# A change to a kernel

A Trainium2 kernel in raw Bass. Each change is traced through the code before it is run; then its result is given, and at the end why.

## The inputs

From the reference program:

~~~python
D_MODEL = 1024
BATCH = 1
SEQ = 1024
DEPTH = 1
CHUNK = 64
Q_BLOCK = 128
HEAD_DIM = 64
SB_HEADS = 8
SW_HEADS = 8
SW_KV_HEADS = 2
SW_GROUP = SW_HEADS // SW_KV_HEADS
SB_WIDTH = SB_HEADS * HEAD_DIM
SW_WIDTH = SW_HEADS * HEAD_DIM
SW_KV_WIDTH = SW_KV_HEADS * HEAD_DIM
MIX_WIDTH = SB_WIDTH + SW_WIDTH
IN_WIDTH = 3 * SB_WIDTH + SW_WIDTH + 2 * SW_KV_WIDTH
IN_SPLITS = [SB_WIDTH, 2 * SB_WIDTH, 3 * SB_WIDTH, 3 * SB_WIDTH + SW_WIDTH,
             3 * SB_WIDTH + SW_WIDTH + SW_KV_WIDTH]
WINDOW = 128
WINDOW_CHUNKS = WINDOW // CHUNK
KV_SPAN = 2 * Q_BLOCK
N_BUCKETS = 32
MAX_DISTANCE = 128
N_EXPERTS = 32
TOP_K = 4
D_FF = 1024
SWIGLU_LIMIT = 7.0
SWIGLU_ALPHA = 1.702
MOE_BLOCK = 128
RMS_EPS = 1e-5
kernel_name = "hybrid_stickbreak_swa_sinks_moe_block"
_drawn_inputs = setup_inputs
def setup_inputs(seed: int = 0) -> dict:
    key = jax.random.key(seed)
    ks = jax.random.split(key, 20)
    f32 = jnp.float32
    n = lambda k, shape, s: (jax.random.normal(k, shape, f32) * s)
    return {
        "x": n(ks[0], (BATCH, SEQ, D_MODEL), 1.0),
        "attn_norm": 1.0 + n(ks[1], (DEPTH, D_MODEL), 0.05),
        "w_in": n(ks[2], (DEPTH, D_MODEL, IN_WIDTH), D_MODEL ** -0.5),
        "b_in": n(ks[3], (DEPTH, IN_WIDTH), 0.02),
        "sb_out_norm": 1.0 + n(ks[4], (DEPTH, SB_WIDTH), 0.05),
        "sw_out_norm": 1.0 + n(ks[5], (DEPTH, SW_WIDTH), 0.05),
        "sinks": n(ks[6], (DEPTH, SW_HEADS), 0.5),
        "rel_bias_table": n(ks[7], (N_BUCKETS, SW_HEADS), 0.5),
        "w_out": n(ks[8], (DEPTH, MIX_WIDTH, D_MODEL), MIX_WIDTH ** -0.5),
        "b_out": n(ks[9], (DEPTH, D_MODEL), 0.02),
        "ffn_norm": 1.0 + n(ks[10], (DEPTH, D_MODEL), 0.05),
        "w_router": n(ks[11], (DEPTH, D_MODEL, N_EXPERTS), D_MODEL ** -0.5),
        "b_router": n(ks[12], (DEPTH, N_EXPERTS), 0.01),
        "w_gate_up": n(ks[13], (DEPTH, N_EXPERTS, D_MODEL, 2 * D_FF), D_MODEL ** -0.5),
        "b_gate_up": n(ks[14], (DEPTH, N_EXPERTS, 2 * D_FF), 0.02),
        "w_down": n(ks[15], (DEPTH, N_EXPERTS, D_FF, D_MODEL), D_FF ** -0.5),
        "b_down": n(ks[16], (DEPTH, N_EXPERTS, D_MODEL), 0.02),
        "final_norm": 1.0 + n(ks[17], (D_MODEL,), 0.05),
    }
def setup_inputs(seed=0):
    import zlib
    import numpy as np
    out = dict(_drawn_inputs(seed))
    spreads = {}
    factors = {'sinks': 6.489, 'b_gate_up': 6.841, 'b_down': 7.836}
    for name, (base, spread) in spreads.items():
        noise = np.random.default_rng([zlib.crc32(name.encode()), seed]).standard_normal(out[name].shape)
        drawn = base * np.exp(spread * noise) if base else spread * noise
        out[name] = __import__('jax').numpy.asarray(drawn.astype(out[name].dtype))
    for name, factor in factors.items():
        out[name] = (out[name] * factor).astype(out[name].dtype)
    return out
~~~

## The kernel

This version passes the check below. Parts that the changes do not touch are left out, as marked.

~~~python
from contextlib import ExitStack
import numpy as np
import concourse.bass as bass
from concourse import mybir
ALU = mybir.AluOpType
ACT = mybir.ActivationFunctionType
AX = mybir.AxisListType
F32 = mybir.dt.float32
F32R = mybir.dt.float32r
BF16 = mybir.dt.bfloat16
I32 = mybir.dt.int32
U32 = mybir.dt.uint32
P = 128
D = 1024
S = 1024
KT = D // P
NT = S // P
HD = 64
NH = 8
FF = 1024
# ... lines 21 to 23 left out
EXTRA = 64
ITEM = P + EXTRA
N_OVER = S * TOPK // (ITEM + 1) + 1
MAX_ITEMS = NE + N_OVER
# ... lines 28 to 30 left out
SPAN = 2 * P
# ... lines 32 to 34 left out
QK_CHUNKS, V_CHUNKS = 13, 5
CHUNKS = QK_CHUNKS + V_CHUNKS
W_SLOTS = 4
PAIRS = NH // 2
ORDER = (0, 4, 13, 1, 5, 14, 12, 2, 6, 15, 17, 3, 7, 16, 8, 9, 10, 11)
PAIR_CHUNKS = (3, 6, 10, 14)
FIRST, AHEAD = 3, (4, 4, 4, 3)
V_ORDER = (13, 14, 15, 17, 16)
HALF = 512
UNITS, RING = 3 * KT, 5
PARTS = (4, 2)
BAND = NH // 2
MIX_TURN = 2 * BAND
LAST = BAND * (NT - 1) + 20
SLOTS = (S // ITEM) * ITEM + ITEM
# ... lines 50 to 52 left out
C_ID, C_CAUSAL, C_TRI = 0, P, 2 * P
# ... lines 54 to 62 left out
def program(nc, x, attn_norm, w_in, b_in, sb_out_norm, sw_out_norm, sinks, rel_bias_table, w_out, b_out,
# ... lines 64 to 73 left out
    with ExitStack() as ctx:
# ... lines 75 to 89 left out
        ident_b = keep("ident_b", [P, P], BF16)
        causal_b = keep("causal_b", [P, P], BF16)
# ... lines 92 to 113 left out
        def kb(name, shape, dtype, k):
            return at(name, shape, dtype, k * KB)
        hT_high = kb("hT_high", [P, KT, S], F32R, 18)
        hT_low = kb("hT_low", [P, KT, S], F32R, 50)
        w_st = kb("w_st", [P, W_SLOTS, KT, P], F32, 82)
        in_high = kb("in_high", [P, 2, KT, P], F32R, 98)
        in_low = kb("in_low", [P, 2, KT, P], F32R, 106)
        qk_pair = kb("qk_pair", [P, 2, 2, S], F32, 114)
        qk_sw = kb("qk_sw", [P, 5, S], F32, 130)
# ... lines 123 to 131 stand in the diff
        onehot = kb("onehot", [NE, REL], F32, 174)
        rel_tab = kb("rel_tab", [NE, NH], F32, 176)
        rel_row = kb("rel_row", [NH, REL], F32, 177)
        inb_rows = kb("inb_rows", [CHUNKS, P], F32, 179)
        xt = kb("xt", [P, 3, D], F32, 190)
        attn_bc = kb("attn_bc", [P, D], F32, 202)
        swbias = kb("swbias", [P, NH, SPAN], F32, 114)
        x2 = kb("x2", [P, 2, D], F32, 122)
        tD = kb("tD", [P, 2, 4, P], F32, 150)
        tC = kb("tC", [P, 2, 2 * SPAN], F32, 162)
        mix_high = kb("mix_high", [P, 2, KT, P], F32R, 166)
        mix_low = kb("mix_low", [P, 2, KT, P], F32R, 174)
        o_row = kb("o_row", [P, 2, 2, 512], F32, 182)
        wo_high = kb("wo_high", [P, KT, D], F32R, 18)
# ... lines 146 to 179 left out
        GT = at("GT", [NE, S], F32, Y + 4 * KB)
# ... lines 181 to 193 left out
        bank = ctx.enter_context(nc.psum_tensor("bank", [P, 8, 512], F32))
        ident = cst[:, C_ID:C_ID + P]
# ... lines 196 to 231 left out
        v_done, o_kept = sem("v_done"), sem("o_kept")
        proj_ready, proj_done = sem("proj_ready"), sem("proj_done")
        bias_ready = sem("bias_ready")
        z_ready, ln_done, sum_done = sem("z_ready"), sem("ln_done"), sem("sum_done")
        logw_ready, w_ready = sem("logw_ready"), sem("w_ready")
        wt_psum, wt_done, o_done = sem("wt_psum"), sem("wt_done"), sem("o_done")
# ... lines 238 to 259 left out
            sem("over_half"), sem("over_psum"), sem("over_gate"), sem("over_sig"), sem("over_act"))
        overT_psum, overT_ready, over_down = sem("overT_psum"), sem("overT_ready"), sem("over_down")
        y_ready = sem("y_ready")
        act_passed, dve_passed, pe_passed, sp_passed, pool_passed = (
# ... lines 264 to 272 stand in the diff
            return SB + BAND * i + BAND - 1
# ... lines 274 to 315 stand in the diff
        def v_half(n):
            c = ORDER[n // 2]
            return 2 * V_ORDER.index(c) + n % 2 if c >= QK_CHUNKS else None
# ... lines 319 to 349 stand in the diff
            if u >= RING:
                return u + 1
            return max(k for k in range(UNITS) if k % RING == u) + 1 - UNITS + RING
        def over_view(parts):
            if parts == 4:
# ... lines 355 to 358 left out
        def _(sp):
            def load_chunk(at):
# ... lines 361 to 363 left out
                if 8 <= c < 12:
                    for half in range(2):
                        c0 = 1536 + HD * (c - 8 + 4 * half)
                        sp.dma_start(w_st[:, slot, :, HD * half:HD * half + HD],
                                     w_in[:, c0:c0 + HD].rearrange("(k p) f -> p k f", p=P)).then_inc(d_w[slot], 16)
                    return
                c0 = {12: 2048, 17: 2176}.get(c, 128 * c if c < 8 else 1024 + 128 * (c - 13))
# ... lines 371 to 410 left out
            sp.wait_ge(z_ready, 3 * SB // PAIRS)
# ... lines 412 to 417 left out
            def load_gu(e, s):
                h, k = s // 4, 2 * (s % 4)
                for g in range(2):
                    c0 = FF * g + HALF * h
# ... lines 422 to 426 left out
            def load_slots(n, e, first):
                def words(rows, k, m, at, word):
                    sp.dma_start(slot_in[rows:rows + m, bass.ds(8 * n + (8 + 2 * k), 2)],
                                 slots[e, bass.ds(first + at, m), word:word + 2]).then_inc(d_slot, 16)
# ... lines 431 to 435 left out
            sp.wait_ge(z_ready, SB)
# ... lines 437 to 507 left out
        def _(pool):
# ... lines 509 to 572 left out
            def add_rows(src, k, parts):
                pool.indirect_dma_start(acc_dram.rearrange("r (q d) -> (r q) d", q=parts), bass.IndirectOffsetOnAxis(
                    ap=scat_idx[:, k:k + 1].bitcast(U32), axis=0), src[:, 0:D // parts], None,
                    compute_op=ALU.add).then_inc(d_scatter, 16)
# ... lines 577 to 629 left out
        def _(pe):
            pe.wait_ge(d_const, 16)
            for t in range(NT):
                pe.wait_ge(xn_done, t + 1)
                for g in range(2):
# ... lines 635 to 637 left out
                    for b in range(4):
                        k = 4 * g + b
                        mm = pe.transpose(bank[:, 4 + n % 2, P * b:P * b + P], xn[:, t % 2, P * k:P * k + P], ident)
                    mm.then_inc(xnT_ready, 1)
# ... lines 642 to 647 left out
            def project_steps(begin, end):
                for step in range(begin, end):
                    c, half, r = step // (2 * HALF_STEPS), step // HALF_STEPS % 2, step % HALF_STEPS
                    n, k = 2 * c + half, r // 3
                    if r == 0:
# ... lines 653 to 657 left out
                        if n >= 1 + early:
                            pe.wait_ge(proj_done, n - early)
                    w_h, w_l = in_high[:, c % 2, k, :], in_low[:, c % 2, k, :]
                    cols = slice(512 * half, 512 * half + 512)
                    a, b = ((w_h, hT_high), (w_l, hT_high), (w_h, hT_low))[r % 3]
                    mm = pe.matmul(bank[:, proj_bank(n), :], a, b[:, k, cols], start=(r == 0), stop=(r == HALF_STEPS - 1))
                    if r == HALF_STEPS - 1:
                        mm.then_inc(proj_ready, 1)
            def wait_group(g):
                if g >= 2:
                    key = groups[g - 2][0]
                    n = sum(is_mix(x[0]) == is_mix(key) for x in groups[:g - 1])
                    if is_mix(key):
                        pe.wait_ge(mix_split, n)
# ... lines 672 to 700 stand in the diff
                    rows = slice(HD * (h // 2), HD * (h // 2) + HD)
                    for a in range(2):
                        mm = pe.matmul(out_z[:, n * a:n * a + n], qk_sw[rows, 2 * (h % 2) + a, i * P:i * P + P],
# ... lines 704 to 727 stand in the diff
                            mm = pe.matmul(bank[:, 6, c0:c0 + HD], tD[:, u % 2, n * a + b, :],
# ... lines 729 to 744 stand in the diff
                    if t == 0:
                        pe.wait_ge(wo_split, KT)
                        pe.wait_ge(logw_ready, SB)
                    else:
                        pe.wait_ge(x2_ready, t)
                for step in steps:
                    k, half = step // 2, step % 2
                    cols = slice(512 * half, 512 * half + 512)
                    m_h, m_l = mix_high[:, t % 2, k, :], mix_low[:, t % 2, k, :]
                    for a, b, first, last in ((m_h, wo_high, k == 0, False), (m_h, wo_low, False, False),
                                              (m_l, wo_high, False, k == KT - 1)):
                        mm = pe.matmul(bank[:, 2 + half, :], a, b[:, k, cols], start=first, stop=last)
                if steps[-1] == 2 * KT - 1:
                    mm.then_inc(op_ready, 1)
            def turn_h2(t, g):
# ... lines 760 to 767 left out
                for b in range(4):
                    k = 4 * g + b
                    mm = pe.transpose(bank[:, 7, P * b:P * b + P], h2[:, P * k:P * k + P], ident)
                mm.then_inc(h2T_psum, 1)
            def router(t):
                pe.wait_ge(h2T_ready, 2 * t + 2)
                for k in range(KT):
                    mm = pe.matmul(bank[:, 7, 0:3 * NE], h2T[:, k, :], wrt[:, k:k + 3, :].rearrange("p k e -> p (k e)"),
                                   start=(k == 0), stop=(k == KT - 1))
                mm.then_inc(lg_ready, 1)
            def ranks(t):
# ... lines 779 to 782 left out
                pe.transpose(bank[0:NE, 7, 2 * P:3 * P], gates[:, t, :], ident).then_inc(rank_ready, 1)
# ... lines 784 to 792 left out
            def after_values(step):
# ... lines 794 to 799 left out
                t = tile_at(step, 9)
                if t is not None:
                    project(t, range(4))
                t = tile_at(step, 17)
                if t is not None:
                    router(t)
                t = tile_at(step, 19)
                if t is not None:
                    ranks(t)
            project_steps(0, 2 * FIRST * HALF_STEPS)
            for n in range(2 * FIRST):
                if v_half(n) is not None:
# ... lines 812 to 819 stand in the diff
                    turn(("v", m))
                if u < SB:
                    project_steps(filled, fill_end[u])
                    filled = fill_end[u]
                else:
                    before_turn(u - SB)
# ... lines 826 to 828 left out
                if u >= SB:
                    after_values(u - SB)
# ... lines 831 to 835 left out
            for s in range(NT):
                mm = pe.matmul(bank[:, 6, 0:NE], ones_b[:], mask_b[:, s, :], start=(s == 0), stop=(s == NT - 1))
            mm.then_inc(rank_ready, 1)
            def turn_rows(n):
                pe.wait_ge(d_gather, 16 * n + 16)
                for b in range(2):
                    for kk in range(4):
                        k = 4 * b + kk
                        mm = pe.transpose(bank[:, 1 + 2 * b, P * kk:P * kk + P], xg[:, 0, P * k:P * k + P], ident)
                    mm.then_inc(xT_psum, 1)
            def turn_extra_rows(n, n_tok):
                with pe.If(n_tok > P):
                    pe.wait_ge(d_gather_over, 16 * n + 16)
                    pe.sem_inc(pe_passed, 1)
                    for k in range(KT):
                        mm = pe.transpose(bank[:, 0, EXTRA * k:EXTRA * k + EXTRA], xg[0:EXTRA, 1, P * k:P * k + P],
                                          cst[0:EXTRA, C_ID:C_ID + EXTRA])
                    mm.then_inc(xo_psum, 1)
# ... lines 854 to 856 left out
            def expert_bias(i, h):
# ... lines 858 to 861 left out
                for g in range(2):
                    c0 = FF * g + HALF * h
                    pe.matmul(bank[:, 2 * h + g, :], pick[:], bias_hl[:, c0:c0 + HALF], start=True, stop=False)
            def hidden(i, h, ks):
                for k in ks:
                    u = KT * h + k
                    pe.wait_ge(split_ready, UNITS * i + u + 1)
                    for g in range(2):
                        w_h = w_high[:, u % RING, HALF * g:HALF * g + HALF]
                        w_l = w_low[:, u % RING, HALF * g:HALF * g + HALF]
                        for a, b, last in ((x_high, w_h, False), (x_high, w_l, False), (x_low, w_h, k == KT - 1)):
                            mm = pe.matmul(bank[:, 2 * h + g, :], a[:, k, :], b, start=False, stop=last)
                    mm.then_inc(unit_used, 1)
            def turn_hidden(i, h):
                pe.wait_ge(act_ready, 2 * i + h + 1)
                for b in range(4):
                    mm = pe.transpose(bank[:, 2 * h, P * b:P * b + P], p_t[h][:, P * b:P * b + P], ident)
                mm.then_inc(actT_psum, 1)
            def down(i, js):
                for j in js:
# ... lines 882 to 887 left out
                    for half in range(2):
                        w_h = w_high[:, u % RING, HALF * half:HALF * half + HALF]
                        w_l = w_low[:, u % RING, HALF * half:HALF * half + HALF]
                        for a, b, first, last in ((act_high, w_h, j == 0, False), (act_high, w_l, False, False),
                                                  (act_low, w_h, False, j == FT - 1)):
                            mm = pe.matmul(bank[:, 4 + half, :], a[:, j, :], b, start=first, stop=last)
                    mm.then_inc(unit_used, 1)
            pick_f, bias_f = pick[:].bitcast(F32), bias_hl[:].bitcast(F32)
            def over_hidden(i, h, parts):
# ... lines 897 to 904 left out
                mm.then_inc((over_half, over_psum)[h], 1)
            def turn_over(i, parts):
# ... lines 907 to 909 left out
                mm.then_inc(overT_psum, 1)
            def over_out(i, parts):
# ... lines 912 to 919 left out
                mm.then_inc(over_down, 1)
# ... lines 921 to 972 left out
            for t in range(NT):
# ... lines 974 to 977 left out
                for half in range(2):
                    mm = pe.matmul(bank[:, 2 * (t % 4) + half, :], GT[:, P * t:P * t + P],
                                   bdown[:, 512 * half:512 * half + 512], start=True, stop=True)
                mm.then_inc(fb_ready, 1)
        @block.scalar
        def _(act):
            steps = [0]
            def chain(ins):
                steps[0] += 1
                ins.then_inc(act_step, 1)
                act.wait_ge(act_step, steps[0])
# ... lines 989 to 996 left out
            def in_high_part(c):
                act.wait_ge(d_w[c % W_SLOTS], 16 * sum(2 if 8 <= ORDER[k] < 12 else 1 for k in range(c % W_SLOTS, c + 1, W_SLOTS)))
# ... lines 999 to 1001 left out
            def projected(n):
                c, half = ORDER[n // 2], n % 2
                act.wait_ge(proj_ready, n + 1)
                m = v_half(n)
                if m is not None:
                    if m >= 2:
                        act.wait_ge(wt_psum, groups_through(("v", m - 2)))
                    dst = v_t[:, m % 2]
                else:
# ... lines 1011 to 1017 stand in the diff
                    dst = dst[:, 512 * half:512 * half + 512]
                query = c < 4 or 8 <= c < 12
                act.activation(dst, bank[:, proj_bank(n), :], ACT.Identity, bias=in_bias[:, c:c + 1],
                               scale=HD ** -0.5 if query else 1.0).then_inc(proj_done, 1)
# ... lines 1022 to 1043 stand in the diff
            square(0)
            square(1)
            for t in range(NT):
                if t + 2 < NT:
                    square(t + 2)
# ... lines 1049 to 1055 left out
            act.wait_ge(setup_done, 2)
            for n in range(2 * FIRST):
                projected(n)
            for n in range(2 * FIRST):
# ... lines 1060 to 1080 stand in the diff
                                             accum_out=row_sum[:, i % 2, c:c + 1])
                    chain(ins)
                    act.sem_inc(w_ready, 1)
            def mix_square(i, part):
                n = 2 * i + part
                if part:
# ... lines 1087 to 1093 stand in the diff
                chain(act.activation(junk[:, 0:512], src, ACT.Square, accum_out=col(24 + n)))
                act.sem_inc(mix_ssq, 1)
            def sink_term(i):
                act.wait_ge(es_in, i + 1)
                act.activation(sw_den[:, 1], sw_den[:, 0], ACT.Exp).then_inc(es_done, 1)
            for u in range(SB + 2):
                if u < SB:
# ... lines 1101 to 1103 left out
                if 1 <= u <= SB:
# ... lines 1105 to 1122 left out
            def mix_high_part(t, part):
                g = first_group[("mix", t, part)]
                act.wait_ge(wt_psum, g + 1)
# ... lines 1126 to 1172 left out
            def over_slots(n, e, first):
                word = 2
                for k, parts in enumerate(PARTS):
                    m = P // parts
                    for q in range(parts):
                        act.dma_start(slot_in[m * q:m * q + m, bass.ds(8 * n + (12 + 2 * k), 2)],
                                      slots[e, bass.ds(first + P, m), word:word + 2]).then_inc(d_over_slot, 16)
# ... lines 1180 to 1268 left out
            with act.Fori(0, n_items) as i:
# ... lines 1270 to 1292 left out
                first = act.value_load(item_tab[0:1, bass.ds(i + (2 * MAX_ITEMS + 1), 1)], min_val=0, max_val=SLOTS - ITEM)
# ... lines 1294 to 1297 left out
            for t in range(NT):
# ... lines 1299 to 1301 left out
                act.wait_ge(act_step, steps[0])
                act.sem_inc(fin_ssq, 1)
        @block.vector
        def _(dve):
            steps = [0]
            def chain(ins):
                steps[0] += 1
                ins.then_inc(dve_step, 1)
                dve.wait_ge(dve_step, steps[0])
# ... lines 1311 to 1316 left out
            def variance(ssq, n, width, dst, src, done):
                dve.wait_ge(ssq, n)
                dve.tensor_scalar(dst, src, 1.0 / width, EPS, ALU.mult, ALU.add).then_inc(done, 1)
            dve.wait_ge(d_attn, 16)
            variance(ssq_done, 1, D, col(8), col(0), var_done)
            def hT_low_part(t):
                for g in range(2):
                    dve.wait_ge(hT_high_done, 2 * t + g + 1)
                    ks, cols = slice(4 * g, 4 * g + 4), slice(P * t, P * t + P)
                    dve.tensor_tensor(hT_low[:, ks, cols], bank[:, 4 + g, :].rearrange("p (k t) -> p k t", k=4),
                                      hT_high[:, ks, cols], ALU.subtract).then_inc(hT_done, 1)
# ... lines 1328 to 1348 left out
            dve.tensor_scalar(in_bias[:, 0:4], in_bias[:, 0:4], HD ** -0.5, None, ALU.mult)
            chain(dve.tensor_scalar(in_bias[:, 8:12], in_bias[:, 8:12], HD ** -0.5, None, ALU.mult))
# ... lines 1351 to 1355 left out
            index_words = record[:].rearrange("p t k (w g) -> p t k w g", g=2)[:, :, :, 0:IDX_WORDS, 0]
            token_rows = cst[:, C_ROWS:C_ROWS + NT * IDX_WORDS].rearrange("p (t w) -> p t w", t=NT)
            for k in range(TOPK):
                chain(dve.tensor_copy(index_words[:, :, k, :], token_rows))
# ... lines 1360 to 1381 stand in the diff
                    dve.wait_ge(v_done, 2 * V_CHUNKS)
                if u >= SB + 2:
                    dve.wait_ge(wt_psum, groups_through(u - 2))
                for a in range(2):
                    h, cols = 2 * j + a, slice(n * a, n * a + n)
                    ins = dve.tensor_tensor_reduce(tC[:, u % 2, cols], z(u)[:, cols], swbias[:, h, SPAN - n:SPAN], 1.0,
                                                   sinks_bc[:, h:h + 1], ALU.add, ALU.max, neg_max[:, i % 2, h:h + 1])
                chain(ins)
                m = neg_max[:, i % 2, 2 * j:2 * j + 2]
                dve.tensor_scalar(m, m, -1.0, None, ALU.mult).then_inc(logw_ready, 1)
            def sw_sinks(i):
                dve.wait_ge(logw_ready, sw_last(i) + 1)
                dve.tensor_tensor(sw_den[:, 0], sinks_bc[:], neg_max[:, i % 2], ALU.add).then_inc(es_in, 1)
            def sw_rows(i):
# ... lines 1396 to 1399 left out
                dve.wait_ge(o_done, sw_last(i) + 1)
                if i >= 2:
                    dve.wait_ge(wt_psum, groups_through(("mix", i - 2, 1)))
# ... lines 1403 to 1406 left out
            def mix_variance(i, part):
                n = 2 * i + part
                variance(mix_ssq, n + 1, 512, col(24 + n), col(24 + n), mix_var)
            def mix_rows(i, part):
                n = 2 * i + part
# ... lines 1412 to 1414 left out
                if i >= 2 and part == 0:
                    dve.wait_ge(wt_psum, groups_through(("mix", i - 2, 0)))
                src = o_row[:, i % 2, 1] if part else o_sb[:, i]
                dve.scalar_tensor_tensor(o_row[:, i % 2, part], src, col(40 + n), mix_bc[:, part],
                                         ALU.mult, ALU.mult).then_inc(mix_ready, 1)
            for u in range(SB):
                for n in halves_at.get(u - 2, ()):
# ... lines 1422 to 1429 stand in the diff
                rows = x2[:, t % 2].rearrange("p (h d) -> p h d", h=2)
                dve.tensor_tensor(rows, bank[:, 2:4, :], rows, ALU.add).then_inc(x2_ready, 1)
            def x2_variance(t):
                variance(x2_ssq, t + 1, D, col(56 + t), col(t), x2_var)
# ... lines 1434 to 1464 left out
            def places(t):
# ... lines 1466 to 1470 left out
                dve.tensor_scalar(slot_row[:, t, :], code4[:, 0:TOPK], -1.0, None, ALU.add)
# ... lines 1472 to 1475 left out
                chain(dve.tensor_reduce(gate4[:], choice[:], AX.X, ALU.add))
# ... lines 1477 to 1479 left out
            def mix_low_part(t, part):
                g = first_group[("mix", t, part)]
                dve.wait_ge(mix_high_ready, 2 * t + part + 1)
                ks = slice(4 * part, 4 * part + 4)
                dve.tensor_tensor(mix_low[:, t % 2, ks, :], bank[:, 4 + g % 2, :].rearrange("p (k t) -> p k t", k=4),
# ... lines 1485 to 1491 stand in the diff
                        dve.tensor_tensor(wo_low[:, k], wo_sb[:, k], wo_high[:, k], ALU.subtract).then_inc(wo_split, 1)
                t = tile_at(step, 20)
                if t is not None:
                    places(t)
                t = tile_at(step, BAND)
                if t is not None:
                    sw_sinks(t)
                t = tile_at(step, 5)
                if t is not None:
                    sw_rows(t)
                t = tile_at(step, 6)
# ... lines 1503 to 1509 left out
                t = tile_at(step, MIX_TURN)
# ... lines 1511 to 1513 left out
                t = tile_at(step, 13)
                if t is not None:
                    residual(t)
                t = tile_at(step, 14)
                if t is not None:
                    x2_variance(t)
                t = tile_at(step, 15)
                if t is not None:
                    normed(t)
# ... lines 1523 to 1529 stand in the diff
                    band(u + 1)
                out_stage(u - SB)
            for step in range(STEPS, LAST + 1):
                out_stage(step)
# ... lines 1534 to 1541 left out
            dve.tensor_scalar(bias_raw[:, FF:2 * FF], bias_raw[:, FF:2 * FF], 1.0, None, ALU.add).then_inc(bias_up, 1)
            def further_items():
                wide = [P, N_OVER, NE]
# ... lines 1545 to 1554 left out
                expert, first, count = ov[:, 0, 0:N_OVER], ov[:, 1, 0:N_OVER], ov[:, 2, 0:N_OVER]
# ... lines 1556 to 1569 left out
            def x_low_part(n):
                for b in range(2):
                    dve.wait_ge(x_high_ready, 2 * n + (b + 1))
                    ks = slice(4 * b, 4 * b + 4)
                    dve.tensor_tensor(x_low[:, ks, :], bank[:, 1 + 2 * b, :].rearrange("p (k t) -> p k t", k=4),
                                      x_high[:, ks, :], ALU.subtract).then_inc(x_split, 1)
# ... lines 1576 to 1584 left out
            with dve.Fori(0, n_items) as i:
                n_tok = dve.value_load(item_tab[0:1, bass.ds(i + MAX_ITEMS, 1)], min_val=0, max_val=ITEM)
                done = [0]
                def own(ins):
                    done[0] += 1
                    ins.then_inc(dve_step, 1)
# ... lines 1591 to 1604 left out
                def act_low_part(h):
                    dve.wait_ge(act_high_ready, 2 * i + h + 1)
                    ks = slice(4 * h, 4 * h + 4)
                    dve.tensor_tensor(act_low[:, ks, :], bank[:, 2 * h, :].rearrange("p (k t) -> p k t", k=4),
                                      act_high[:, ks, :], ALU.subtract).then_inc(act_split, 1)
# ... lines 1610 to 1691 left out
def kernel(**inputs):
# ... lines 1693 to 1699 left out
    args = [nc.dram_tensor(n, a.shape, mybir.dt.from_np(a.dtype), kind="ExternalInput").ap() for n, a in arrays.items()]
    args.append(nc.dram_tensor("out_0", (1, S, D), F32, kind="ExternalOutput").ap())
# ... lines 1702 to 1704 left out
~~~

## The check

Each version is built for the chip and then run in the instruction-level simulator with its race detector on. The run must end, and the outputs must be finite and agree with the reference within bounds. A version can fail by a data race, a semaphore race, a deadlock, NaN or inf, wrong values, a read of memory that it has not written, or a refusal by the build. The simulator fills memory that was never written with NaN and refuses most reads of bytes that still belong to an earlier tile. The race detector takes semaphore waits and drains, with what follows from them, as order. Queue order serves between TensorE's matmuls and transposes, except in the row-tile case below; on another engine it does not order a compute instruction's write after an earlier compute instruction's read, whatever the distance. It also counts as data races, when nothing orders them, two engines on one PSUM bank and 32-partition quadrant, reads included; two matmuls from different row tiles of one tiling mode into one bank and quadrant; and two Pool instructions in which different Q7 cores both read or both write the same 16 partitions, the cores being counted from each operand's start partition. A wait on an engine's compute instruction covers its earlier compute instructions. Most reads of SBUF or PSUM bytes last written under another tensor's name are refused, padding included.

## Change 1, to the kernel above

~~~diff
--- before.py
+++ after.py
@@ -123,9 +123,9 @@
         v_pair = kb("v_pair", [P, 2, NT, P], F32, 150)
         v_sw = kb("v_sw", [P, NT, P], F32, 158)
         v_t = kb("v_t", [P, 2, 512], F32, 162)
-        tA = kb("tA", [P, 2, S], F32, 166)
-        tB = kb("tB", [P, 2, S], F32, 174)
-        wT = kb("wT", [P, 2, NT, P], F32, 182)
+        tA = kb("tA", [P, 2, 2, 512], F32, 166)
+        tB = kb("tB", [P, 2, 2, 512], F32, 174)
+        wT = kb("wT", [P, 2, 2, 4, P], F32, 182)
         o_sb = kb("o_sb", [P, NT, 512], F32, 190)
         mix_bc = kb("mix_bc", [P, 2, 512], F32, 110)
         xn = kb("xn", [P, 2, D], F32, 166)
@@ -264,9 +264,10 @@
             sem("act_passed"), sem("dve_passed"), sem("pe_passed"), sem("sp_passed"), sem("pool_passed"))
         fb_ready, fin_sum, fin_ssq, fin_var, fin_rstd, fin_ready = (
             sem("fb_ready"), sem("fin_sum"), sem("fin_ssq"), sem("fin_var"), sem("fin_rstd"), sem("fin_ready"))
-        units = [(i, 2 * p + a, "sb") for p in range(PAIRS) for i in range(NT) for a in range(2)]
+        units = [(i, p, part) for p in range(PAIRS) for i in range(NT) for part in ((1, 0) if i >= 4 else (0,))]
         SB = len(units)
-        units += [(i, j, "sw") for i in range(NT) for j in range(BAND)]
+        PER = SB // PAIRS
+        units += [(i, j, None) for i in range(NT) for j in range(BAND)]
         NU = len(units)
         STEPS = NU - SB
         def sw_last(i):
@@ -274,42 +275,30 @@
         def tile_at(step, after):
             t, rest = divmod(step - after, BAND)
             return t if rest == 0 and 0 <= t < NT else None
-        def blocks(u):
-            i, _, kind = units[u]
-            return i + 1 if kind == "sb" else 2 * min(i + 1, 2)
-        z_bank, prev = [], []
-        holder, nxt = [-1] * 4, 0
-        for u in range(SB):
-            wide = blocks(u) > 4
-            if wide and nxt % 2:
-                nxt += 1
-            b = nxt % 4
-            held = [b, b + 1] if wide else [b]
-            z_bank.append(b)
-            prev.append(max(holder[k] for k in held))
-            for k in held:
-                holder[k] = u
-            nxt = b + len(held)
-        prev += [holder[0], holder[1]] + list(range(SB, NU - 2))
+        def keys_of(u):
+            i, _, part = units[u]
+            return (4, i - 3) if part else (0, min(i + 1, 4))
+        def opens(u):
+            return units[u][2] == 1 or units[u][0] < 4
+        def closes(u):
+            return units[u][2] == 0
+        tile_end = [u for u in range(SB) if closes(u)]
+        def sizes(key):
+            if not isinstance(key, int):
+                return [4]
+            return [keys_of(key)[1]] * 2 if key < SB else [2 * min(units[key][0] + 1, 2)]
         def z(u):
-            n = blocks(u)
-            if units[u][2] == "sw":
-                return bank[:, u % 2, 0:n * P]
-            if n > 4:
-                return bank[:, z_bank[u]:z_bank[u] + 2, :].rearrange("p a b -> p (a b)")[:, 0:n * P]
-            return bank[:, z_bank[u], 0:n * P]
+            if u < SB:
+                return bank[:, 2 * (u % 2):2 * (u % 2) + 2, 0:keys_of(u)[1] * P]
+            return bank[:, u % 2, 0:sizes(u)[0] * P]
         HALF_STEPS = 3 * KT
         fill_end, halves_at, at_step = [], {}, 2 * FIRST * HALF_STEPS
         for p in range(PAIRS):
-            begin = at_step
-            for j in range(16):
-                part = range(12) if j < 12 else range(12, 16)
-                whole = sum(q // 2 + 1 for q in part)
-                so_far = sum(q // 2 + 1 for q in part if q <= j)
-                first, steps = (0, 3) if j < 12 else (3, AHEAD[p] - 3)
-                want = begin + 2 * HALF_STEPS * first + 2 * HALF_STEPS * steps * so_far // whole
-                stop = min(want, (at_step // HALF_STEPS + 1) * HALF_STEPS) if j not in (11, 15) else want
-                halves_at[16 * p + j] = range(at_step // HALF_STEPS, stop // HALF_STEPS)
+            begin, work = at_step, [keys_of(PER * p + j)[1] + 1 for j in range(PER)]
+            for j in range(PER):
+                want = begin + 2 * HALF_STEPS * AHEAD[p] * sum(work[:j + 1]) // sum(work)
+                stop = min(want, (at_step // HALF_STEPS + 1) * HALF_STEPS) if j < PER - 1 else want
+                halves_at[PER * p + j] = range(at_step // HALF_STEPS, stop // HALF_STEPS)
                 at_step = stop
                 fill_end.append(stop)
         assert at_step == 2 * CHUNKS * HALF_STEPS
@@ -319,31 +308,30 @@
         def v_halves_at(u):
             return [v_half(n) for n in halves_at.get(u, ()) if v_half(n) is not None]
         groups, first_group = [], {}
-        def add_groups(key, n):
+        def add_groups(key):
             first_group[key] = len(groups)
-            for b in range(0, n, 4):
-                groups.append((key, b, min(4, n - b)))
+            for part, n in enumerate(sizes(key)):
+                groups.append((key, part, n))
         for n in range(2 * FIRST):
             if v_half(n) is not None:
-                add_groups(("v", v_half(n)), 4)
+                add_groups(("v", v_half(n)))
         for u in range(NU):
             for m in v_halves_at(u - 1):
-                add_groups(("v", m), 4)
+                add_groups(("v", m))
             if tile_at(u - SB, MIX_TURN) is not None:
                 for part in range(2):
-                    add_groups(("mix", tile_at(u - SB, MIX_TURN), part), 4)
-            add_groups(u, blocks(u))
+                    add_groups(("mix", tile_at(u - SB, MIX_TURN), part))
+            add_groups(u)
         for step in range(STEPS, LAST):
             if tile_at(step, MIX_TURN) is not None:
                 for part in range(2):
-                    add_groups(("mix", tile_at(step, MIX_TURN), part), 4)
+                    add_groups(("mix", tile_at(step, MIX_TURN), part))
         def proj_bank(n):
             return 6 if n < 2 * FIRST and n % 2 else 7
         def is_mix(key):
             return not isinstance(key, int) and key[0] == "mix"
         def groups_through(key):
-            n = blocks(key) if isinstance(key, int) else 4
-            return first_group[key] + (n + 3) // 4
+            return first_group[key] + len(sizes(key))
         def emptied_through(key):
             return sum(not is_mix(g[0]) for g in groups[:groups_through(key)])
         def slot_free(u):
@@ -672,29 +660,27 @@
                     else:
                         pe.wait_ge(wt_done, n)
             def turn(key):
-                n = blocks(key) if isinstance(key, int) else 4
                 if isinstance(key, int):
                     pe.wait_ge(w_ready, key + 1)
-                    src = tB[:, key % 2, :] if key < SB else tC[:, key % 2, :]
+                    src = [tA[:, key % 2, a, :] for a in range(2)] if key < SB else [tC[:, key % 2, :]]
                 elif key[0] == "v":
                     pe.wait_ge(proj_done, 2 * ORDER.index(V_ORDER[key[1] // 2]) + key[1] % 2 + 1)
-                    src = v_t[:, key[1] % 2]
+                    src = [v_t[:, key[1] % 2]]
                 else:
                     pe.wait_ge(mix_ready, 2 * key[1] + key[2] + 1)
-                    src = o_row[:, key[1] % 2, key[2], :]
-                for b in range(n):
-                    g = first_group[key] + b // 4
-                    if b % 4 == 0:
-                        wait_group(g)
-                    mm = pe.transpose(bank[:, 4 + g % 2, P * (b % 4):P * (b % 4) + P], src[:, P * b:P * b + P], ident)
-                    if b % 4 == 3 or b == n - 1:
-                        mm.then_inc(wt_psum, 1)
+                    src = [o_row[:, key[1] % 2, key[2], :]]
+                for a, n in enumerate(sizes(key)):
+                    g = first_group[key] + a
+                    wait_group(g)
+                    for b in range(n):
+                        mm = pe.transpose(bank[:, 4 + g % 2, P * b:P * b + P], src[a][:, P * b:P * b + P], ident)
+                    mm.then_inc(wt_psum, 1)
             def scores(u):
-                i, h, kind = units[u]
-                if prev[u] >= 0:
-                    pe.wait_ge(logw_ready, prev[u] + 1)
-                cols, out_z = blocks(u) * P, z(u)
-                if kind == "sw":
+                i, h, part = units[u]
+                if u >= 2:
+                    pe.wait_ge(logw_ready, u - 1)
+                if u >= SB:
+                    cols, out_z = sizes(u)[0] * P, z(u)
                     if u == SB:
                         pe.wait_ge(proj_done, 2 * CHUNKS)
                     k0, n = max(i - 1, 0) * P, cols // 2
@@ -704,24 +690,26 @@
                                        qk_sw[rows, 4, k0:k0 + n], start=True, stop=True)
                     mm.then_inc(z_ready, 1)
                     return
-                p = h // 2
-                if u % 16 == 0:
-                    pe.wait_ge(proj_done, 2 * PAIR_CHUNKS[p])
-                q, k, r0 = qk_pair[:, p % 2, 0], qk_pair[:, p % 2, 1], HD * (h % 2)
-                for c0 in range(0, cols, 512):
-                    n = min(512, cols - c0)
-                    pe.matmul(out_z[:, c0:c0 + n], q[r0:r0 + HD, i * P:i * P + P],
-                              k[r0:r0 + HD, c0:c0 + n], start=True, stop=c0 + n < cols)
-                pe.matmul(out_z[:, P * i:P * i + P], ident_b[:], causal_b[:], start=False, stop=True).then_inc(z_ready, 1)
+                if u % PER == 0:
+                    pe.wait_ge(proj_done, 2 * PAIR_CHUNKS[h])
+                b0, n = keys_of(u)
+                for a in range(2):
+                    rows = slice(HD * a, HD * a + HD)
+                    mm = pe.matmul(z(u)[:, a, :], qk_pair[rows, h % 2, 0, i * P:i * P + P],
+                                   qk_pair[rows, h % 2, 1, b0 * P:(b0 + n) * P], start=True, stop=not opens(u))
+                if opens(u):
+                    for a in range(2):
+                        mm = pe.matmul(z(u)[:, a, P * (n - 1):P * n], ident_b[:], causal_b[:], start=False, stop=True)
+                mm.then_inc(z_ready, 1)
             def values(u):
-                i, h, kind = units[u]
+                i, h, part = units[u]
                 pe.wait_ge(wt_done, emptied_through(u))
-                if kind == "sw":
+                if u >= SB:
                     if u == SB:
-                        pe.wait_ge(o_kept, SB // 2)
+                        pe.wait_ge(o_kept, len(tile_end))
                     if h == 0 and i >= 1:
                         pe.wait_ge(o_row_done, i)
-                    n = blocks(u) // 2
+                    n = sizes(u)[0] // 2
                     for a in range(2):
                         c0, k0 = HD * (2 * h + a), HD * (h // 2)
                         for b in range(n):
@@ -729,16 +717,22 @@
                                            v_sw[:, i - n + 1 + b, k0:k0 + HD], start=(b == 0), stop=(b == n - 1))
                     mm.then_inc(o_done, 1)
                     return
-                n = blocks(u)
-                p, j, c0 = h // 2, u // 2, HD * (h % 2)
-                if u % 16 == 0:
-                    pe.wait_ge(v_done, 2 * (V_ORDER.index(QK_CHUNKS + p) + 1))
-                if u % 2 == 0 and j >= 1:
-                    pe.wait_ge(o_kept, j)
-                for b in range(n):
-                    mm = pe.matmul(bank[:, 6, c0:c0 + HD], wT[:, u % 2, b, :], v_pair[:, p % 2, b, c0:c0 + HD],
-                                   start=(b == 0), stop=(b == n - 1))
-                mm.then_inc(o_done, 1)
+                if not closes(u):
+                    return
+                if u % PER == 0:
+                    pe.wait_ge(v_done, 2 * (V_ORDER.index(QK_CHUNKS + h) + 1))
+                if u > 0:
+                    pe.wait_ge(o_kept, tile_end.index(u))
+                parts = [u] if opens(u) else [u - 1, u]
+                for a in range(2):
+                    c0 = HD * a
+                    for part in parts:
+                        b0, n = keys_of(part)
+                        for b in range(n):
+                            mm = pe.matmul(bank[:, 6, c0:c0 + HD], wT[:, part % 2, a, b, :],
+                                           v_pair[:, h % 2, b0 + b, c0:c0 + HD],
+                                           start=part == parts[0] and b == 0, stop=part == u and b == n - 1)
+                mm.then_inc(o_done, len(parts))
             def project(t, steps):
                 if steps[0] == 0:
                     pe.wait_ge(mix_split, 2 * t + 2)
@@ -812,8 +806,7 @@
                     turn(("v", v_half(n)))
             ahead, filled = 0, 2 * FIRST * HALF_STEPS
             for u in range(NU):
-                reach = 1 if u >= SB else 3
-                while ahead < NU and ahead <= u + (2 if ahead < SB and blocks(ahead) > 4 else 1 if ahead > SB else reach):
+                while ahead < NU and ahead <= u + 1:
                     scores(ahead)
                     ahead += 1
                 for m in v_halves_at(u - 1):
@@ -1011,7 +1004,7 @@
                     if c < 8:
                         p = c % 4
                         if p >= 2:
-                            act.wait_ge(z_ready, 16 * (p - 1))
+                            act.wait_ge(z_ready, PER * (p - 1))
                         dst = qk_pair[:, p % 2, c // 4]
                     else:
                         dst = qk_sw[:, c - 8]
@@ -1022,22 +1015,20 @@
                 if half == 1 and n // 2 + 2 < CHUNKS:
                     in_high_part(n // 2 + 2)
             def empty(key):
-                n = blocks(key) if isinstance(key, int) else 4
-                for b in range(0, n, 4):
-                    g = first_group[key] + b // 4
-                    w = min(4, n - b)
+                for a, w in enumerate(sizes(key)):
+                    g = first_group[key] + a
                     act.wait_ge(wt_psum, g + 1)
                     src = bank[:, 4 + g % 2, 0:w * P].rearrange("p (k t) -> p k t", k=w)
                     if not isinstance(key, int):
                         m = key[1]
                         p, half = V_ORDER[m // 2] - QK_CHUNKS, m % 2
                         if p >= 2 and p < PAIRS:
-                            act.wait_ge(o_done, 16 * (p - 1))
+                            act.wait_ge(o_done, PER * (p - 1))
                         dst = v_sw[:, 4 * half:4 * half + 4, :] if p == PAIRS else v_pair[:, p % 2, 4 * half:4 * half + 4, :]
                     else:
-                        if b == 0 and key >= 2:
+                        if a == 0 and key >= 2:
                             act.wait_ge(o_done, key - 1)
-                        dst = wT[:, key % 2, b:b + w, :] if key < SB else tD[:, key % 2, 0:w, :]
+                        dst = wT[:, key % 2, a, 0:w, :] if key < SB else tD[:, key % 2, 0:w, :]
                     act.copy(dst, src).then_inc(wt_done, 1)
                     if not isinstance(key, int):
                         act.sem_inc(v_done, 1)
@@ -1060,21 +1051,21 @@
                 if v_half(n) is not None:
                     empty(("v", v_half(n)))
             def softplus_tail(u):
-                a = tA[:, u % 2, 0:blocks(u) * P]
+                a = tA[:, u % 2, :, 0:keys_of(u)[1] * P]
                 act.wait_ge(z_ready, u + 1)
                 if u >= 2:
-                    act.wait_ge(sum_done, u - 1)
+                    act.wait_ge(wt_psum, groups_through(u - 2))
                 chain(act.activation(a, z(u), ACT.Abs))
                 chain(act.activation(a, a, ACT.Exp, scale=-1.0))
                 act.activation(a, a, ACT.Ln, bias=1.0).then_inc(ln_done, 1)
             def weights(u):
-                i, h, kind = units[u]
+                i, h, part = units[u]
                 act.wait_ge(logw_ready, u + 1)
-                if kind == "sb":
-                    a = tB[:, u % 2, 0:blocks(u) * P]
+                if u < SB:
+                    a = tA[:, u % 2, :, 0:keys_of(u)[1] * P]
                     act.activation(a, a, ACT.Exp).then_inc(w_ready, 1)
                 else:
-                    n = blocks(u) * P // 2
+                    n = sizes(u)[0] * P // 2
                     for k in range(2):
                         a, c = tC[:, u % 2, n * k:n * k + n], 2 * h + k
                         ins = act.activation(a, a, ACT.Exp, bias=neg_max[:, i % 2, c:c + 1],
@@ -1087,7 +1078,7 @@
                     act.wait_ge(o_row_done, i + 1)
                     src = o_row[:, i % 2, 1]
                 else:
-                    act.wait_ge(o_kept, SB // 2 - NT + i + 1)
+                    act.wait_ge(o_kept, len(tile_end) - NT + i + 1)
                     if i == 0:
                         act.wait_ge(wo_split, KT)
                     src = o_sb[:, i]
@@ -1360,22 +1351,23 @@
             dve.wait_ge(d_vb, 48)
             dve.wait_ge(d_relw, 16)
             def stick(u):
-                n = blocks(u) * P
-                ta, tb = tA[:, u % 2, 0:n], tB[:, u % 2, 0:n]
+                n = keys_of(u)[1] * P
+                ta, tb = tA[:, u % 2, :, 0:n], tB[:, u % 2, :, 0:n]
                 dve.wait_ge(ln_done, u + 1)
                 chain(dve.scalar_tensor_tensor(ta, z(u), 0.0, ta, ALU.max, ALU.add))
-                if u >= 2:
-                    dve.wait_ge(wt_psum, groups_through(u - 2))
-                dve.tensor_tensor_scan(tb[:, ::-1], ta[:, ::-1], ta[:, ::-1], 0.0, ALU.add, ALU.max).then_inc(sum_done, 1)
+                for a in range(2):
+                    so_far = 0.0 if opens(u) else tB[:, (u - 1) % 2, a, 0:1]
+                    ins = dve.tensor_tensor_scan(tb[:, a, ::-1], ta[:, a, ::-1], ta[:, a, ::-1], so_far, ALU.add, ALU.max)
+                ins.then_inc(sum_done, 1)
                 dve.wait_ge(sum_done, u + 1)
-                dve.tensor_tensor(tb, z(u), tb, ALU.subtract).then_inc(logw_ready, 1)
+                dve.tensor_tensor(ta, z(u), tb, ALU.subtract).then_inc(logw_ready, 1)
             def keep_out(j):
-                dve.wait_ge(o_done, 2 * j + 2)
+                dve.wait_ge(o_done, tile_end[j] + 1)
                 p, i = j // NT, j % NT
                 dve.tensor_copy(o_sb[:, i, P * p:P * p + P], bank[:, 6, 0:P]).then_inc(o_kept, 1)
             def band(u):
                 i, j, _ = units[u]
-                n = blocks(u) * P // 2
+                n = sizes(u)[0] * P // 2
                 dve.wait_ge(z_ready, u + 1)
                 if u == SB:
                     dve.wait_ge(bias_ready, 2)
@@ -1422,8 +1414,8 @@
                     if n % 2 == 1 and n // 2 + 2 < CHUNKS:
                         in_low_part(n // 2 + 2)
                 stick(u)
-                if u >= 4 and u % 2 == 0:
-                    keep_out(u // 2 - 2)
+                if u >= 2 and closes(u - 2):
+                    keep_out(tile_end.index(u - 2))
             def residual(t):
                 dve.wait_ge(op_ready, t + 1)
                 dve.wait_ge(xb_ready, t + 1)
@@ -1485,7 +1477,7 @@
                                   mix_high[:, t % 2, ks, :], ALU.subtract).then_inc(mix_split, 1)
             def out_stage(step):
                 if step == 0:
-                    keep_out(SB // 2 - 1)
+                    keep_out(len(tile_end) - 1)
                 if step < 4:
                     for k in range(2 * step, 2 * step + 2):
                         dve.wait_ge(wo_high_ready, k + 1)
@@ -1523,7 +1515,6 @@
                 t = tile_at(step, 18)
                 if t is not None:
                     routing(t)
-            keep_out(SB // 2 - 2)
             band(SB)
             for u in range(SB, NU):
                 if u + 1 < NU:
~~~

### Trace

1. Hunks in order.
 - tA and tB become [P,2,2,512]; wT becomes [P,2,2,4,P].
 - Units become (tile, pair, part), both heads together. New: PER, keys_of, opens, closes, tile_end, sizes; `z(u)` is a bank pair. The fill schedule is rewritten.
 - Groups come from `sizes`.
 - `turn` reads tA, not tB. `scores` waits `logw_ready` at u-1. `values` runs only on closers and adds `len(parts)` to `o_done`.
 - PE lookahead is u+1. Waits on `z_ready` and `o_done` use PER.
 - `empty` writes the new wT; `softplus_tail` waits on `wt_psum`; `weights` works on tA.
 - `stick` carries a scan across parts; `keep_out` follows closers; one trailing `keep_out` goes.

2. Unit counts. One pair holds tiles 0..3 with one unit and 4..7 with two: 12. SB=48, PER=12, 32 closers. Tile 7 gives part 1 = blocks 4..7, then part 0 = blocks 0..3. No unit exceeds 4 blocks, so 512 columns fit one bank per head. Each buffer is 2*2*512*4 = 8 KiB per partition, as before, so the neighbours at 174, 182 and 190 KiB hold.

3. Fill schedule. The works of one pair are 2,3,4,5,2,5,3,5,4,5,5,5, total 48. With AHEAD 4 the stops are 8,20,24,48,64,72,96,116,120,144,168,192, so halves end at j=2,3,5,6,8,9,10,11, never two in a unit. With AHEAD 3 the last is 144. Sum: 144+192*3+144 = 864 = 2*18*24, so the assert holds. `scores(12)` is issued in iteration 11 and needs 12 halves projected; the 12th ended at j=9. For pairs 2 and 3 the needed 20 and 28 halves also end at j=9.

4. PSUM for scores. Unit u writes banks 2*(u%2) and the next. Head 0 uses rows 0..63 and head 1 rows 64..127. Could different row tiles meet in a bank? Each head has its own bank; `ident_b` follows with 128 rows. Reuse waits `logw_ready` u-1, counting unit u-2, whose last z read carries that increment. ACT's Abs read of z precedes `ln_done`, which DVE awaits. Unit 48 uses bank 0 after unit 46, and unit 49 uses bank 1 after logw 48. `project` uses banks 2 and 3 after `logw_ready` SB. Closed. Start flags: one start per bank, the causal matmul accumulates on the last block, which is block i for both kinds of opener.

5. The scan. `so_far` reads `tB[:, (u-1)%2, a, 0:1]`. The reversed scan writes its total at column 0, and the previous `stick` waited `sum_done` u, so the read is fresh. The Trainium skill's Vector page speaks of a `tensor_tensor_scan` with a pointer scalar, so that operand is a form the engine has. With nonnegative softplus terms, add then max gives the running sum. Does unit u overwrite tB slot u%2 while unit u-1 still reads its carry? Unit u-1's wait on `sum_done` covers it. The subtract read of u-2 is covered by later chain waits. Closed.

6. tA in place. DVE writes z minus sum to ta after `sum_done`; ACT waits `logw_ready`, applies Exp; PE waits `w_ready`. Slot reuse at u waits `wt_psum` through u-2, so PE has read it, and by that chain ACT and DVE have finished too.

7. wT and `o_done`. `empty(u)` waits `o_done` u-1. For opener 8 and closer 9 (tile 6), `values(9)` adds 2, reaching 10; `empty(10)` needs 9. `empty(8)` needs 7, and `values(7)` gives 8. No value is requested that a later unit alone must supply. The v_pair waits 12 and 24 match PER increments per pair. An increment of 2 on a matmul: the Trainium skill's overview lists compute semaphores as incrementing by 1, yet no printed line shows that the builder refuses 2. All increments come from PE and every wait is a threshold, so the step is unambiguous.

8. Bank 6. Closer u waits `o_kept` equal to its tile index. DVE does `keep_out` for u-2 after `stick(u)`. Head 1's start follows head 0's finished group, so cleared bits harm nothing. Unit 45 is kept at u=47 and unit 47, index 31, in `out_stage(0)`; unit 46 does not close. All 32 are kept. `values(48)` waits 32; `band(49)`, before that `keep_out`, needs only `scores(49)`, issued in PE iteration 48 before its turn.

9. Does the new wait in `softplus_tail` deadlock? It needs `turn(u-2)` complete. Without a V group, group (u-2,1) needs (u-3,1) emptied. The ACT loop runs to SB+2, which fits emptying u-2 in iteration u, so u-3 is emptied before. With a V group before unit 9 (v_halves_at(8)), group (9,1) needs that V group emptied before `softplus_tail(11)`. The lines that place V emptying on ACT, 1105 to 1122, are left out. If it comes right after unit 8 in iteration 10, the path runs; if it comes with unit 9 in iteration 11, ACT waits on itself. The printed lines do not decide it, and this remains the main exposure.

10. Later overlays. mix_high over tA is written after a mix turn, later on PE than turn(47). mix_low over tB follows through that same chain. o_row over wT waits `o_done` 52, past `values(47)`. tD over v_pair slot 0 waits `o_done` 47, past pair 2. swbias over qk_pair slot 0 waits `z_ready` 36, the end of pair 2; x2 waits 48. All hold.

11. Weighing. No printed line yields a race, stale read or wrong sum. The riskiest new access is the tA write in `softplus_tail`, closed against PE's reads by `act.wait_ge(wt_psum, groups_through(u - 2))`; its hang risk rests on unprinted V emptying. The forecast is a pass, with deadlock as the main alternative.

Verdict before the run: it passes the check (chance of passing: 66 in 100).

### Result

The version deadlocked.

~~~text
DeadlockException: Deadlock detected!
simulate(): machine quiescent with 41 timeline(s) still parked — deadlock:
  core 0 I-223: parked on SemWait { wait: SyncWait { sync_type: semaphore, id: 169, ant_name: Some("proj_ready"), wait_mode: sem_ge_imm, wait_value: Some(36), wait_reg: None }, receive_overhead_ns: 0 }
  core 0 I-3362: parked on SemWait { wait: SyncWait { sync_type: semaphore, id: 170, ant_name: Some("proj_done"), wait_mode: sem_ge_imm, wait_value: Some(36), wait_reg: None }, receive_overhead_ns: 29 }
~~~

## Trying a fix

The message parks one wait at `proj_ready` 36, which is `sp.wait_ge(proj_ready, 2 * CHUNKS)` on SP, and one at `proj_done` 36, which is `pe.wait_ge(proj_done, 2 * CHUNKS)` in `scores(48)`. The new lookahead `ahead <= u + 1` issues `scores(48)` in iteration 47, before that iteration's `project_steps`. Pair 3 now spreads 144 steps over all 12 units, with stops 6, 15, 24, 42, 48, 63, 72, 87, 96, 114, 120, 144, so half 35 ends only in iteration 47. PE waits for a half it has yet to issue. The new `work` line set this off; the old plan gave the last units of pair 3 no steps. Pair 3 must finish earlier. Ending at j=9 copies the distance at which `scores(12)`, `scores(24)` and `scores(36)` get their halves.

~~~diff
--- before.py
+++ after.py
@@ -295,5 +295,5 @@
         fill_end, halves_at, at_step = [], {}, 2 * FIRST * HALF_STEPS
         for p in range(PAIRS):
-            begin, work = at_step, [keys_of(PER * p + j)[1] + 1 for j in range(PER)]
+            begin, work = at_step, [keys_of(PER * p + j)[1] + 1 if p < PAIRS - 1 or j < PER - 2 else 0 for j in range(PER)]
             for j in range(PER):
                 want = begin + 2 * HALF_STEPS * AHEAD[p] * sum(work[:j + 1]) // sum(work)
~~~

Pair 3's works now sum to 38, with stops 7, 18, 24, 48, 60, 72, 90, 96, 120, 144, 144, 144. Half 35 ends in iteration 45, two before `scores(48)`, and the total stays 864, so the assert holds. No unit ends two halves, and chunks 9, 10 and 11 bring no V groups. The remaining risk is the banded phase, which the hang hid: its buffer overlays and bank reuse trace clean in the printed lines, so a pass is likelier. Chance of passing: 77 in 100.

The patched version passed the check.

The pass confirms that half 35 in iteration 45 comes soon enough for `scores(48)`, and that the banded phase behind the hang holds under this check; the patched version was not run on a chip. The patch cures the fault. It gives up projection steps to interleave in the last two units of pair 3.

## Why change 1 failed

On one in-order queue, a wait must not stand before the instructions whose results it needs. The rule comes from the code, where `scores(ahead)` precedes `project_steps` in each iteration. Before the change the last pair had `AHEAD[p] - 3` = 0 steps after j=11, so projection ended at u=59, before `scores(64)` at u=61. A chip would likewise hang (not run): the Trainium skill's TensorE page has MATMULs start and complete in program order.

The trace in hindsight. Step 3 went wrong. It tested `pe.wait_ge(proj_done, 2 * PAIR_CHUNKS[h])` for units 12, 24 and 36, but not the fourth boundary, unit 48, which waits for `2 * CHUNKS`. It wrote "With AHEAD 3 the last is 144" without asking in which iteration that falls, and took the total of 864 as sufficient. Setting fill_end[47] against the iteration that issues `scores(48)` would have shown the fault by hand.

Step 8 treated unit 48's `o_kept` wait and passed over its `proj_done` wait, so the PE iteration 48 on which it relies for `scores(49)` is never reached. Step 4 likewise covered only its banks.

Step 9 looked for a hang in the emptying of V groups. The patched version leaves the halves of pairs 0 to 2, and with them all V groups, where they were, and it passes, so that suspicion is not a fault under this check.

To carry over. When a change moves interleaved filler work or the lookahead on one in-order queue, compare every wait on that work, the one at the final boundary included, with the place in the queue where the last piece that the wait needs is issued, the order inside one iteration included. A right total says nothing about whether it comes before the wait.
